# A change to a kernel

A Trainium2 kernel in raw Bass. Each change is traced through the code before it is run; then its result is given, and at the end why.

## The inputs

From the reference program:

~~~python
D_MODEL = 1024
BATCH = 1
SEQ = 256
DEPTH = 2
GRID_W = 64
CTX_LEN = 256
N_SUB = 3
D_FF = 2816
NA_HEADS = 8
NA_HEAD_DIM = 64
NA_KH = 8
NA_KW = 16
ML_HEADS = 4
ML_HEAD_DIM = 128
ML_CHUNK = 128
ROPE_THETA = 10000.0
SG_CHUNK = 128
SG_WIDTH = 2048
SG_GROUPS = 8
NA_WIDTH = NA_HEADS * NA_HEAD_DIM
ML_WIDTH = ML_HEADS * ML_HEAD_DIM
MIX_WIDTH = NA_WIDTH + ML_WIDTH
N_GATES = 4 * ML_HEADS
P_EVEN = 3 * NA_WIDTH + 4 * ML_WIDTH + N_GATES
SPLITS = (NA_WIDTH, 2 * NA_WIDTH, 3 * NA_WIDTH, 3 * NA_WIDTH + ML_WIDTH, 3 * NA_WIDTH + 2 * ML_WIDTH,
          3 * NA_WIDTH + 3 * ML_WIDTH, 3 * NA_WIDTH + 4 * ML_WIDTH)
N_EVEN = (DEPTH + 1) // 2
N_ODD = DEPTH // 2
EPS = 1e-6
HEAD_DIM = 64
BLOCK = 128
A_HEADS = 8
A_KV_HEADS = 2
WINDOW = 128
B_HEADS = 8
FOX_BIAS_INIT = 3.0
C_HEADS = 8
IDX_HEADS = 4
IDX_DIM = 64
DSA_TOPK_MAX = 256
D_HEADS = 8
MLA_Q_RANK = 256
MLA_KV_RANK = 128
MLA_NOPE = 64
MLA_ROPE = 32
MLA_V = 64
N_EXPERTS = 16
N_GROUPS = 4
TOPK_GROUPS = 1
def setup_inputs(seed=0):
    out = dict(first_inputs(seed))
    for name, value in second_inputs(seed + 1).items():
        if name != "x":
            out[name + "_2"] = value
    return out
def setup_inputs(seed=0):
    import zlib
    import numpy as np
    out = dict(_drawn_inputs(seed))
    spreads = {}
    factors = {'na_rpb': 8.0,
     'ml_head_g': 4.599,
     'sg_ln_g': 4.643,
     'sg_ln_b': 8.0,
     'even_b_f_2': 64.0,
     'even_sinks_2': 5.742,
     'odd_q_norm_2': 8.0,
     'odd_kv_norm_2': 8.0}
    for name, (base, spread) in spreads.items():
        noise = np.random.default_rng([zlib.crc32(name.encode()), seed]).standard_normal(out[name].shape)
        drawn = base * np.exp(spread * noise) if base else spread * noise
        out[name] = jnp.asarray(drawn.astype(out[name].dtype))
    for name, factor in factors.items():
        out[name] = (out[name] * factor).astype(out[name].dtype)
    return out
~~~

## The kernel

This version passes the check below. Parts that the changes do not touch are left out, as marked.

~~~python
from contextlib import ExitStack, nullcontext
import numpy as np
import concourse.bass as bass
from concourse import mybir
F32 = mybir.dt.float32
F32R = mybir.dt.float32r
I32 = mybir.dt.int32
ALU = mybir.AluOpType
ACT = mybir.ActivationFunctionType
AX = mybir.AxisListType
P = 128
D = 1024
KC = 8
T = 256
DFF = 2816
NF = 22
TILES = 16
SLAB = TILES * P
NR = 4
NB = 3
NM = 3
# ... lines 22 to 35 stand in the diff
    def then_inc(self, sem, n):
        return self
class Counting:
    def nothing(self, *a, **k):
# ... lines 40 to 47 left out
    def Else(self):
        return nullcontext()
class Lane:
# ... lines 51 to 57 stand in the diff
def bc(ap, n):
    return ap.unsqueeze(1).to_broadcast([P, n, ap.shape[-1]])
SELECTION_STEPS = 14
# ... lines 61 to 68 left out
HALF = T + 2
# ... lines 70 to 76 left out
def program(nc, dram):
    ctx = ExitStack()
    def signal(name, step=1):
        return Signal(ctx.enter_context(nc.semaphore(name)), step)
    def sb(where, name, shape, dt=F32):
        return where.enter_context(nc.sbuf_tensor(name, shape, dt))
    result = signal("s_result")
    act_out = signal("s_act_out")
    dve_out = signal("s_dve_out")
# ... lines 86 to 95 left out
    banks = [ctx.enter_context(nc.psum_tensor(f"bank{i}", [P, 512], F32)) for i in range(8)]
    bank_of = {}
# ... lines 98 to 101 left out
    hh = sb(ctx, "hh", [P, KC, HALF + W1], F32R)
    hl = sb(ctx, "hl", [P, KC, HALF + W1], F32R)
# ... lines 104 to 106 left out
    sq = sb(ctx, "sq", [P, 2, 512])
# ... lines 108 to 119 left out
    ident = const(ctx, "ident", [P, P])
    bmod = const(ctx, "bmod", [P, 2, 72])
    ng = const(ctx, "ng", [P, 7, KC])
    lng = const(ctx, "lng", [P, 8, KC])
# ... lines 124 to 165 left out
            na.bias = sb(ph, "bias", [P, 2, T])
# ... lines 167 to 245 left out
    def moe_room(l):
        q = Room()
        moes.append(q)
        with ExitStack() as ph:
# ... lines 250 to 252 left out
            q.R = [sb(ph, f"R{l}_{i}", [P, 2, 16]) for i in range(6)]
# ... lines 254 to 256 left out
            q.sm = sb(ph, f"sm{l}", [P, 8, 2])
            q.tri = const(ph, f"tri{l}", [P, P], dram["tri"])
            q.iota = const(ph, f"iota{l}", [P, T], dram["iota"].partition_broadcast(P))
# ... lines 260 to 266 stand in the diff
            q.PT = sb(ph, f"PT{l}", [P, 2 * T], F32R)
            q.gG = sb(ph, f"gG{l}", [P, 2, 4])
            q.H = sb(ph, f"mH{l}", [P, 2, 512])
# ... lines 270 to 326 left out
    NA = [("na", qb, h) for pair in range(4) for qb in range(2) for h in (2 * pair, 2 * pair + 1)]
    EV = units_of(["sw"]) + [("fo", qb, h) for half in range(2) for qb in range(2) for h in range(4 * half, 4 * half + 4)]
    OD = units_of(["la", "ds"])
# ... lines 330 to 347 left out
    def tensor_program(e):
# ... lines 349 to 352 left out
        def mm(out, lhsT, rhs, start, stop):
            return e.matmul(out, lhsT, rhs, start=start, stop=stop, skip_group_check=True)
        def claim(b, key, by, *drained):
            if b in st.drain:
                w.wait_ge(*st.drain[b])
            st.drain[b] = (by, *drained)
            bank_of[key] = b
            return banks[b]
        def bank(key, by, *drained):
# ... lines 362 to 364 left out
            return claim((st.turn - 1) % 8, key, by, *drained)
# ... lines 366 to 375 left out
        def tiles(names):
            i, at = divmod(st.tile, TILES)
# ... lines 378 to 1049 left out
        def moe(l):
            q = moes[l]
            one = q.gs[:, 1, :].rearrange("p (q g) -> p q g", q=2)
            b = claim(7, ("rank", l), dve_out, "moe", l, "rank")
            w.wait_ge(dve_out, "moe", l, "group")
            w.wait_ge(const_in[f"tri{l}"], 0)
            c = claim(4, ("count", l), dve_out, "moe", l, "most")
            mm(c[:, 0:4], ones[:], one[:, 0, :], True, False)
            mm(c[:, 0:4], ones[:], one[:, 1, :], False, True).then_inc(*result("count", l))
            mm(b[:, 0:8], q.tri[:], q.gs[:, 1, :], True, False)
            mm(b[:, 4:8], ones[:], one[:, 0, :], False, True).then_inc(*result("rank", l))
            def scatter(g, n, b0, ds=range(KC)):
                S = n // P
                for d in ds:
                    b = claim(b0 + d % 2, ("scat", l, g, d), dve_out, "moe x", l, g, d)
                    w.wait_ge(act_out, "PT", l, g)
                    w.wait_ge(dve_out, "YL", l, g, d // 4)
                    for s_ in range(S):
                        o = slice(T * s_, T * s_ + T)
                        mm(b[:, 0:T], q.YH[:, s_, P * d:P * d + P], q.PT[:, o], s_ == 0, False)
                        ins = mm(b[:, 0:T], q.YL[:, s_, P * d:P * d + P], q.PT[:, o], False, s_ == S - 1)
                    ins.then_inc(*result("scat", l, g, d))
            def gather(g, n, ds):
                w.wait_ge(act_out, "xt", l, 1, 2)
                w.wait_ge(dve_out, "pm", l, g)
# ... lines 1075 to 1103 stand in the diff
                        claim(b, ("gate", l, g, x, b), act_out, "silu m", l, g, x)
                    product(x, 0, bs, "moe a", l, g, x)
                def up(x):
                    bs = (2, 3)[0:S]
                    for b in bs:
                        claim(b, ("up", l, g, x, b), dve_out, "mH", l, g, x)
                    product(x, 1, bs, "moe b", l, g, x)
                def turn_h(x):
                    bs = (3,) if S == 1 else (2, 3)
                    for b in bs:
                        claim(b, ("turn h", l, g, x, b), dve_out, "HL", l, g, x)
                    w.wait_ge(dve_out, "mH", l, g, x)
                    for (s_, _), b in zip(blocks, bs):
                        for c in range(4):
                            ins = e.transpose(banks[b][:, P * c:P * c + P], q.H[:, s_, P * c:P * c + P], ident[:])
                    ins.then_inc(*result("turn h", l, g, x))
                def down(x, *cs):
                    for c in cs:
                        for half in range(2):
                            bs = (4 + half, 6 + half)[0:S]
                            if x == 0 and c == 0:
                                for b in bs:
                                    claim(b, ("down", l, g, b), dve_out, "YL", l, g, half)
# ... lines 1127 to 1131 left out
                def back(*ds):
                    if g:
                        scatter(g - 1, n, 6, ds)
                gate(0)
                if g == 0:
                    b = claim(6, ("spread", l), act_out, "spread", l)
# ... lines 1138 to 1150 left out
                    down(x - 1, 2, 3)
                    gate(x + 1)
                    up(x + 1)
# ... lines 1154 to 1171 stand in the diff
                gather(0, n, range(KC))
                gates(0, n)
                for g in range(4):
                    group(g, n)
                for b in range(8):
# ... lines 1177 to 1182 left out
                    else:
                        st.drain[b] = (dve_out, "YL", l, 3, b % 2)
# ... lines 1185 to 1190 left out
                for d in range(KC):
                    end_back(l, d)
                result.mark("moe", l)
# ... lines 1194 to 1205 stand in the diff
        ffn(1, 0)
        token_roots(1, dve_out, "tmp", 1, 2 * KC - 1)
        st.kept.add(bank_of["roots", 1])
# ... lines 1209 to 1220 left out
    def scalar_program(e):
# ... lines 1222 to 1224 left out
        def split_upto(n):
            while st.split < min(n, 4 * len(order)):
# ... lines 1227 to 1232 left out
                e.activation(wh[i % NB][:, o], raw[i % NR][:, o], ACT.Copy).then_inc(*slab_high(st.split + m))
                st.split += m
        def taken(n):
            for i in range(-(-st.tile // 4), -(-(st.tile + n) // 4)):
                if st.fine or i % 4 == 0:
                    split_upto(i + 4 * NB - 3 if st.fine else i + 4 * NB)
            st.tile += n
# ... lines 1240 to 1249 left out
        def square(nm, n, k, *x):
# ... lines 1251 to 1260 left out
            e.activation((sq4 if n == T else sq)[:, k % deep, :], X[:, k, 0:n], ACT.Square).then_inc(*act_out("square", nm, k))
        def fold_shift(nm, *free):
            row, shift, _ = fold_terms[nm]
# ... lines 1264 to 1266 left out
            e.activation(hh[:, :, o:o + 2], mvec(row, shift).unsqueeze(2).to_broadcast([P, KC, 2]), ACT.Copy).then_inc(*act_out("shift", nm))
        def fold(nm, k, *x):
# ... lines 1269 to 1273 left out
            e.activation(hh[:, k, o:o + T], X[:, k, 0:T], ACT.Copy, scale=g[:, k:k + 1]).then_inc(*act_out("zh", nm, k))
# ... lines 1275 to 1277 left out
        def first_mods():
# ... lines 1279 to 1285 left out
            e.activation(rs[:], banks[bank_of["roots", 0]][:], ACT.Copy).then_inc(*act_out("rs", 0))
            w.wait_ge(result, "row", KC - 1)
            for i in range(2):
                e.activation(held[:, i, :], banks[bank_of["row", i]][0:2, :], ACT.Copy).then_inc(*act_out("held", i))
        def norm(nm, terms, tmp, *h_free):
            if h_free:
                w.wait_ge(result, "h read", *h_free)
            for u in range(KC * len(terms)):
                if nm == 0:
# ... lines 1295 to 1298 left out
                    e.activation(hh[:, k, T * wi:T * wi + T], tmp[:, u % 4, :], ACT.Copy).then_inc(*act_out("hh", nm, u))
                    continue
                wi, k = divmod(u, KC)
                row, shift, _ = terms[wi]
                w.wait_ge(dve_out, "tmp", nm, u)
                e.activation(hh[:, k, T * wi:T * wi + T], tmp[:, u % 4, :], ACT.Identity,
                             bias=mvec(row, shift)[:, k:k + 1]).then_inc(*act_out("hh", nm, u))
        def ffn(u, nm):
            f = ffns[u]
            n = f.n
            for half, nf in enumerate(f.parts):
                f0 = sum(f.parts[:half])
                for i in range(f0, f0 + nf):
                    taken(2 * KC)
                    s_ = f.s[:, i % 2, 0:n]
                    if nm in fold_at:
# ... lines 1315 to 1317 left out
                        e.activation(s_, s_, ACT.Silu, bias=f.s[:, i % 2, T:T + 1]).then_inc(*act_out("silu", u, i))
# ... lines 1319 to 1326 left out
                    e.activation(f.H[:, i - f0, :], f.f[:, i % 2, 0:n], ACT.Copy).then_inc(*act_out("H", u, i))
# ... lines 1328 to 1341 left out
        def attention(name, units, a):
            for u in range(len(units) + 4):
                v = u - 2
                if 0 <= v < len(units):
# ... lines 1346 to 1350 left out
                    e.activation(a.ET[:, v % 3, 0:n], banks[2 + v % 2][:, 0:n], ACT.Copy).then_inc(*act_out("ET", name, v))
# ... lines 1352 to 1373 left out
        def mixer0():
# ... lines 1375 to 1437 left out
            def scaled_keys(n, unit):
# ... lines 1439 to 1446 left out
                e.activation(ml.KS[:, n % 3, :], X[:, 2 * ch + h // 2, o:o + P], ACT.Copy,
                             scale=ml.CC[:, col + 4:col + 5]).then_inc(*act_out("ks", n))
# ... lines 1449 to 1493 left out
        def gating_mixer():
# ... lines 1495 to 1516 left out
            def layer_norms():
                w.wait_ge(dve_out, "v mean")
                for q in range(2):
                    for half in range(2):
                        act(sq[:].rearrange("p a b -> p (a b)"), sg.v[:, q, D * half:D * half + D], ACT.Square,
                            bias=sg.st[:, q, 7:8], accum_out=sg.st[:, q, half:half + 1], key=("v square", q, half))
# ... lines 1523 to 1551 left out
        def end_norm(l):
# ... lines 1553 to 1557 left out
            for i, (d0, d1) in enumerate(TOKEN_PIECES):
                for s_ in range(2):
                    e.activation(q.Xt[:, s_, P * d0:P * d1], banks[bank_of["end xt", l, s_, i]][:, 0:P * (d1 - d0)], ACT.Identity,
                                 scale=q.rt[:, s_:s_ + 1], bias=q.rt[:, 2 + s_:3 + s_]).then_inc(*act_out("xn", l, s_, i))
            act_out.mark("moe", l)
            if l:
                for d in END_ACT:
                    w.wait_ge(result, "back", l, d)
                    e.activation(X[:, d, 0:T], banks[bank_of["back", l, d]][:, 0:T], ACT.Identity, scale=lng[:, 3, d:d + 1],
                                 bias=lng[:, 7, d:d + 1]).then_inc(*act_out("ln x", nm, d))
# ... lines 1568 to 1572 left out
        def even_mixer():
# ... lines 1574 to 1586 left out
            e.activation(ev.ch[0:8, :], ev.fr[:, 2, :], ACT.Copy).then_inc(*act_out("cum high"))
            w.wait_ge(const_in["sel8"], 0)
            e.activation(ev.sr[:], ev.s8[:], ACT.Copy).then_inc(*act_out("sel8"))
            w.wait_ge(result, "eva")
            w.wait_ge(dve_out, "root t")
            for q in range(2):
                e.activation(ev.vA[:, q, :], banks[bank_of["eva", q]][:, 0:P], ACT.Copy, scale=ev.rt[:, q:q + 1]).then_inc(*act_out("eva", q))
# ... lines 1594 to 1599 left out
            for q in range(2):
                e.activation(ev.vB[:, q, :], banks[bank_of["evb", q]][:], ACT.Copy, scale=ev.rt[:, q:q + 1]).then_inc(*act_out("evb", q))
            attend(1)
            def turned(i):
                w.wait_ge(result, "turn", "ev", i)
                e.activation(hh[:, 2 * i:2 * i + 2, T:2 * T], banks[bank_of["turn", "ev", i]][:].rearrange("p (c t) -> p c t", c=2),
                             ACT.Copy).then_inc(*act_out("turn h", "ev", i))
# ... lines 1607 to 1638 left out
        def odd_mixer():
# ... lines 1640 to 1646 left out
            def high():
                for k in range(3):
                    w.wait_ge(dve_out, "oc", k)
                    e.activation(od.ch[:, k, :], od.cq[:, k, :], ACT.Copy).then_inc(*act_out("och", k))
            def p(chunks, key, dst, scale=1.0, m0=0, pumps=False, units=(0, 0), middle=None):
                for m in range(m0, m0 + chunks):
# ... lines 1653 to 1662 left out
                    for out, r in dst(m):
                        e.activation(out, banks[bank_of[key, m]][r, 0:T], ACT.Copy, scale=scale).then_inc(*act_out(key, m))
# ... lines 1665 to 1682 left out
            def q_part(m):
# ... lines 1684 to 1686 left out
                for out, r in [(od.qr[:, m - 4, :], slice(0, P))] if m > 3 else [(od.qz[0:64, hd, :], half_rows(hd)) for hd in (2 * m, 2 * m + 1)]:
                    e.activation(out, b[r, 0:T], ACT.Copy, scale=float(96.0 ** -0.5)).then_inc(*act_out("uq", m))
# ... lines 1689 to 1691 left out
            for m in range(4):
                taken(1)
                w.wait_ge(result, "ukvk", m)
                for hd in (2 * m, 2 * m + 1):
                    e.activation(od.kz[0:64, hd, :], banks[bank_of["ukvk", m]][half_rows(hd), 0:T], ACT.Copy).then_inc(*act_out("ukvk", m))
# ... lines 1697 to 1700 left out
            for q in range(2):
                e.activation(od.vD[:, q, :], banks[bank_of["ovd", q]][:], ACT.Copy).then_inc(*act_out("ovd", q))
# ... lines 1703 to 1707 left out
            def turned(i):
                w.wait_ge(result, "turn", "od", i)
                e.activation(hh[:, 2 * i:2 * i + 2, T:2 * T], banks[bank_of["turn", "od", i]][:].rearrange("p (c t) -> p c t", c=2),
                             ACT.Copy).then_inc(*act_out("turn h", "od", i))
# ... lines 1712 to 1722 left out
        def moe(l, *before):
# ... lines 1724 to 1731 left out
            e.activation(q.R[0][:], q.lg[:], ACT.Sigmoid).then_inc(*act_out("aff", l))
            w.wait_ge(dve_out, "mean rs", l)
            w.wait_ge(result, "xt", l, KC - 1)
            w.wait_ge(dve_out, "stats", l, 2)
            for i in range(3):
                d0, d1 = TOKEN_PIECES[i]
                for s_ in range(2):
                    e.activation(q.Xt[:, s_, P * d0:P * d1], banks[bank_of["xt", l, s_, i]][:, 0:P * (d1 - d0)], ACT.Identity,
                                 scale=q.rt[:, s_:s_ + 1], bias=q.rt[:, 2 + s_:3 + s_]).then_inc(*act_out("xt", l, s_, i))
            def gather(g, n, ds):
                w.wait_ge(result, "h read", *(("moe", l, g - 1) if g else ("wo0", "wo1")[l:l + 1]))
                def high(d):
                    w.wait_ge(act_out, "xe t", l, g, d)
                    e.activation(hh[:, d, 0:n], sq4[:, d % 4, 0:n], ACT.Copy).then_inc(*act_out("xe", l, g, d))
                for d in ds:
                    w.wait_ge(result, "xe", l, g, d)
                    if g or d > 3:
                        w.wait_ge(dve_out, "xe l", l, *((g, d - 4) if d > 3 else (g - 1, d + 4)))
                    e.activation(sq4[:, d % 4, 0:n], banks[bank_of["xe", l, g, d]][:, 0:n], ACT.Identity,
                                 scale=lng[:, 2 * l, d:d + 1], bias=lng[:, 4 + 2 * l, d:d + 1]).then_inc(*act_out("xe t", l, g, d))
# ... lines 1752 to 1763 stand in the diff
                    if x:
                        w.wait_ge(dve_out, "mH", l, g, x - 1)
                    for s_, last, _ in blocks:
                        b = banks[x % 2 if S == 1 else s_]
                        ended(e.activation(q.s[:, s_, :], b[:], ACT.Silu), last, "silu m", l, g, x)
                def turn_h(x):
# ... lines 1770 to 1772 left out
                    for s_, last, c in blocks:
                        o = banks[3 if S == 1 else 2 + s_][:].rearrange("p (c t) -> p c t", c=4)
                        ended(e.activation(q.HH[:, x % 2, :, c], o, ACT.Copy), last, "HH", l, g, x)
                gate(0)
                if g == 0:
                    w.wait_ge(result, "spread", l)
                    e.activation(rs[:], banks[bank_of["spread", l]][:], ACT.Copy).then_inc(*act_out("spread", l))
# ... lines 1780 to 1807 stand in the diff
                    w.wait_ge(result, "down", l, g, 3, 3, half)
                    for s_, last, _ in blocks:
                        ended(e.activation(q.YH[:, s_, o], banks[4 + 2 * s_ + half][:], ACT.Copy), last, "YH", l, g, half)
                if g == 3:
                    taken(2 * KC)
            def groups(n):
                gather(0, n, range(KC))
                for g in range(4):
                    group(g, n)
# ... lines 1817 to 1827 stand in the diff
        norm(0, [(0, 0, 1), (2, 0, 1)], ffns[1].tmp)
        split_upto(8)
        w.wait_ge(cb_in, 0)
# ... lines 1831 to 1853 left out
    def vector_program(e):
# ... lines 1855 to 1858 left out
        def split_upto(n):
            while st.split < min(n, 4 * len(order)):
# ... lines 1861 to 1864 left out
                e.tensor_tensor(wl[i % NB][:, o], raw[i % NR][:, o], wh[i % NB][:, o].bitcast(F32), ALU.subtract).then_inc(*slab_low(st.split + m))
# ... lines 1866 to 1868 left out
        def taken(n):
            for i in range(-(-st.tile // 4), -(-(st.tile + n) // 4)):
                if st.upto and i % 4 == 0:
                    mod_blocks(st.upto(st.slab))
                    st.slab += 1
                if st.fine or i % 4 == 0:
                    split_upto(i + 4 * NB - 3 if st.fine else i + 4 * NB)
            st.tile += n
# ... lines 1877 to 1882 left out
        def mod_blocks(upto):
            while st.block < upto:
# ... lines 1885 to 1890 left out
                src, at = mod_ring(n), KC * term + m
                for who in reversed(range(both(g))):
# ... lines 1893 to 1897 left out
                    e.tensor_tensor_reduce(out, src, cB[n >= EARLY][:, who, :], 1.0, bmod[:, l, at:at + 1], ALU.mult, ALU.add,
                                           MV[:, l if who == 0 else 2, at:at + 1]).then_inc(*dve_out("block", n, who))
# ... lines 1900 to 1903 left out
        def inv_root(nm, n, scale, eps):
# ... lines 1905 to 1907 left out
            e.tensor_scalar(rs[:, 0:n], b[:, 0:n], scale, eps, ALU.mult, ALU.add).then_inc(*dve_out("mean", nm))
# ... lines 1909 to 1911 left out
        def token_inverse(nm):
# ... lines 1913 to 1916 left out
            w.wait_ge(const_in["ident"], 0)
# ... lines 1918 to 1951 left out
        def fold_begin(nm):
# ... lines 1953 to 1955 left out
            row, shift, scale = fold_terms[nm]
            o = fold_at[nm] + T
            behind()
            e.scalar_tensor_tensor(GV[:, 0, :], mvec(row, scale), 1.0, ng[:, nm, :], ALU.add, ALU.mult).then_inc(*dve_out("gv", nm, 0))
            w.wait_ge(act_out, "shift", nm)
            e.tensor_tensor(hl[:, :, o:o + 2], mvec(row, shift).unsqueeze(2).to_broadcast([P, KC, 2]), hh[:, :, o:o + 2].bitcast(F32),
                            ALU.subtract).then_inc(*dve_out("shift", nm))
        def fold(nm, k):
# ... lines 1964 to 1966 left out
            e.scalar_tensor_tensor(hl[:, k, o:o + T], X[:, k, 0:T], g[:, k:k + 1], hh[:, k, o:o + T].bitcast(F32), ALU.mult,
                                   ALU.subtract).then_inc(*dve_out("zl", nm, k))
# ... lines 1969 to 1978 left out
        def first_norm(terms, tmp):
            w.wait_ge(dve_out, "gv", 0, len(terms) - 1)
            for k in range(KC + 1):
                if k < KC:
                    w.wait_ge(dve_out, "xr", k)
                    for wi, (row, shift, _) in enumerate(terms):
                        u = 2 * k + wi
                        if k >= 2:
                            w.wait_ge(dve_out, "hl", 0, u - 4)
                        e.tensor_scalar(tmp[:, u % 4, :], ffns[1].xr[:, k, T * wi:T * wi + T], GV[:, wi, k:k + 1],
                                        mvec(row, shift)[:, k:k + 1], ALU.mult, ALU.add).then_inc(*dve_out("tmp", 0, u))
                if k:
                    o = 2 * ((k - 1) % 2)
                    w.wait_ge(act_out, "hh", 0, 2 * k - 1)
                    e.tensor_tensor(hl[:, k - 1, 0:2 * T], tmp[:, o:o + 2, :].rearrange("p a t -> p (a t)"), hh[:, k - 1, 0:2 * T].bitcast(F32),
                                    ALU.subtract).then_inc(*dve_out("hl", 0, 2 * k - 2))
# ... lines 1995 to 1997 left out
        def norm(nm, g, terms, n, tmp):
# ... lines 1999 to 2010 left out
            for u in range(U + 1):
# ... lines 2012 to 2022 left out
                if u:
                    wi, k = divmod(u - 1, KC)
                    c = slice(T * wi, T * wi + T)
                    row, shift, _ = terms[wi]
# ... lines 2027 to 2125 left out
        def residual(name, d, scale=None, o=0):
# ... lines 2127 to 2596 left out
        def odd_mixer():
# ... lines 2598 to 2669 left out
            def turned(i):
                w.wait_ge(act_out, "turn h", "od", i)
                e.tensor_tensor(hl[:, 2 * i:2 * i + 2, T:2 * T], banks[bank_of["turn", "od", i]][:].rearrange("p (c t) -> p c t", c=2),
                                hh[:, 2 * i:2 * i + 2, T:2 * T].bitcast(F32), ALU.subtract).then_inc(*dve_out("turn l", "od", i))
# ... lines 2674 to 2692 left out
        def moe(l, *before):
# ... lines 2694 to 2758 left out
            w.wait_ge(result, "count", l)
            step(e.tensor_reduce(q.most[:], banks[bank_of["count", l]][0:1, 0:4], AX.X, ALU.max), "most")
# ... lines 2761 to 2765 left out
            def places(*gs):
                for g in gs:
                    for t in range(2):
                        e.tensor_scalar(q.Pm[:, g, t, :], q.iota[:], q.rank[:, t, g:g + 1], one[:, t, g:g + 1],
                                        ALU.is_equal, ALU.mult).then_inc(*dve_out("pm", l, g))
# ... lines 2771 to 2783 left out
            def scatter(g, b0, ds=range(KC)):
                for d in ds:
# ... lines 2786 to 2791 left out
                                           ALU.add).then_inc(*dve_out("moe x", l, g, d))
            def gather(g, n, ds):
                for d in ds:
# ... lines 2795 to 2800 stand in the diff
                behind()
                e.tensor_copy(q.gG[:, 0:S, :], banks[3][:, 0:4 * S].rearrange("p (s x) -> p s x", x=4)).then_inc(*dve_out("ge", l, g))
            def group(g, n):
                S = n // P
                blocks = [(s_, s_ == S - 1, slice(P * s_, P * s_ + P)) for s_ in range(S)]
                def ended(ins, last, *key):
                    if last:
                        ins.then_inc(*dve_out(*key))
# ... lines 2809 to 2814 stand in the diff
                    w.wait_ge(dve_out, "ge", l, g)
                    w.wait_ge(act_out, "silu m", l, g, x)
                    if x:
                        w.wait_ge(result, "turn h", l, g, x - 1)
                    for s_, last, _ in blocks:
                        ended(e.scalar_tensor_tensor(q.H[:, s_, :], q.s[:, s_, :], q.gG[:, s_, x:x + 1], banks[2 + s_][:],
                                                     ALU.mult, ALU.mult), last, "mH", l, g, x)
                def turn_h(x):
                    w.wait_ge(act_out, "HH", l, g, x)
                    for s_, last, c in blocks:
                        o = banks[3 if S == 1 else 2 + s_][:].rearrange("p (c t) -> p c t", c=4)
                        ended(e.tensor_tensor(q.HL[:, x % 2, :, c], o, q.HH[:, x % 2, :, c].bitcast(F32), ALU.subtract), last, "HL", l, g, x)
# ... lines 2827 to 2829 left out
                back(2, 3)
                taken(4 * KC)
                back(4, 5)
# ... lines 2833 to 2854 stand in the diff
                    o = slice(512 * half, 512 * half + 512)
                    w.wait_ge(act_out, "YH", l, g, half)
                    for s_, last, _ in blocks:
                        ended(e.tensor_tensor(q.YL[:, s_, o], banks[4 + 2 * s_ + half][:], q.YH[:, s_, o].bitcast(F32), ALU.subtract),
                              last, "YL", l, g, half)
            def groups(n):
                gather(0, n, range(KC))
                gates(0, n)
                e.tensor_tensor(rs[:].rearrange("p (b t) -> p b t", b=4), bc(ident[:], 4), q.rt[:].unsqueeze(2).to_broadcast([P, 4, P]),
# ... lines 2864 to 2869 left out
                        end_stats(l, 0, d - 5)
                end_stats(l, 1, 0, 1)
                end_stats(l, 2, 0, 1)
# ... lines 2873 to 2883 stand in the diff
        norm(0, 0, [(0, 0, 1), (2, 0, 1)], 2 * T, ffns[1].tmp)
        st.upto = early_upto
        ffn(1, 0)
# ... lines 2887 to 2906 left out
    def pool_program(e):
# ... lines 2908 to 2925 left out
        def sloped(name, a, u, dist):
            _, qb, h = (EV if name == "ev" else OD)[u]
# ... lines 2928 to 2949 left out
        def bias(u):
            _, qb, h = NA[u]
            if u >= 2:
                w.wait_ge(pool_out, "bias sum", u - 2)
            e.dma_start(na.bias[:, u % 2, :], dram["nabias"][:, h, qb, :]).then_inc(*bias_in[u % 2](u))
# ... lines 2955 to 2957 left out
        for u in range(16):
# ... lines 2959 to 2962 left out
            e.tensor_tensor(na.added[:, u % 2, 0:T], na.bias[:, u % 2, :], na.mask[:, NA[u][1], :],
                            ALU.add).then_inc(*pool_out("bias sum", u))
# ... lines 2965 to 2979 left out
        w.wait_ge(dve_out, "hl", 4, KC - 1)
# ... lines 2981 to 2995 left out
        for u in range(16, 32):
            _, qb, h = EV[u]
# ... lines 2998 to 3001 left out
        for l, before in ((0, "even phase"), (1, "odd phase")):
# ... lines 3003 to 3027 left out
            w.wait_ge(const_in["lng"], 0)
            for m, i, key in ((q.wg, 2 * l, "wg"), (q.wb, 4 + 2 * l, "wb")):
                w.wait_ge(pool_out)
                e.tensor_tensor(m[:], q.rw[:], lng[:, i, :].unsqueeze(2).to_broadcast([P, KC, 16]), ALU.mult).then_inc(*pool_out(key, l))
# ... lines 3032 to 3038 left out
            for d in range(KC):
# ... lines 3040 to 3045 left out
                e.tensor_scalar(x, x, lng[:, 2 * l, d:d + 1], lng[:, 4 + 2 * l, d:d + 1], ALU.mult, ALU.add).then_inc(*pool_out("ln x", l, d))
# ... lines 3047 to 3075 left out
        s.count = 0
    block = ctx.enter_context(nc.Block())
    @block.sync
    def _(e):
        sync_program(e)
    @block.gpsimd
    def _(e):
        pool_program(e)
    @block.scalar
    def _(e):
        scalar_program(e)
    @block.vector
    def _(e):
        vector_program(e)
    @block.tensor
    def _(e):
# ... lines 3092 to 3095 left out
def shape_constants():
# ... lines 3097 to 3132 left out
    def blocks(a):
# ... lines 3134 to 3243 left out
~~~

## The check

Each version is built for the chip and then run in the instruction-level simulator with its race detector on. The run must end, and the outputs must be finite and agree with the reference within bounds. A version can fail by a data race, a semaphore race, a deadlock, NaN or inf, wrong values, a read of memory that it has not written, or a refusal by the build. The simulator fills memory that was never written with NaN and refuses most reads of bytes that still belong to an earlier tile.

## Change 1, to the kernel above

~~~diff
--- before.py
+++ after.py
@@ -22,14 +22,19 @@
 BIG = 1e30
 ALPHA = float(4 ** 0.25)
 class Signal:
+    arm = None
     def __init__(self, sem, step=1):
         self.sem, self.step, self.count, self.at = sem, step, 0, {}
     def __call__(self, *key):
-        self.count += self.step
-        self.at[key] = self.count
-        return self.sem, self.step
+        return self.times(1, *key)
     def mark(self, *key):
-        self.at[key] = self.count
+        self.at[key] = self.at[Signal.arm, key] = self.count
+    def times(self, n, *key):
+        self.count += n * self.step
+        self.mark(*key)
+        return self.sem, n * self.step
+    def value(self, key):
+        return self.at.get((Signal.arm, key), self.at.get(key))
 class Room:
     pass
 class Counted:
@@ -51,7 +56,7 @@
     def __init__(self, e):
         self.e, self.heard, self.counting = e, {}, isinstance(e, Counting)
     def wait_ge(self, signal, *key):
-        n = signal.count if not key else signal.at.get(key, 0) if self.counting else signal.at[key]
+        n = signal.count if not key else signal.value(key) or 0 if self.counting else signal.value(key)
         if self.heard.get(signal, 0) < n:
             self.heard[signal] = n
             self.e.wait_ge(signal.sem, n)
@@ -260,7 +265,7 @@
             q.rank = sb(ph, f"rank{l}", [P, 2, 4])
             q.most = sb(ph, f"most{l}", [1, 1])
             q.flag = sb(ph, f"flag{l}", [1, 1], I32)
-            q.Pm = sb(ph, f"Pm{l}", [P, 4, 2, T])
+            q.Pm = sb(ph, f"Pm{l}", [P, 4, 2, T], F32R)
             q.Xt = sb(ph, f"Xt{l}", [P, 2, D])
             q.YH = sb(ph, f"YH{l}", [P, 2, D], F32R)
             q.YL = sb(ph, f"YL{l}", [P, 2, D], F32R)
@@ -1075,29 +1080,46 @@
                 for d in ds:
                     b = claim(d % 2, ("xe", l, g, d), act_out, "xe t", l, g, d)
                     for s_ in range(2):
-                        ins = mm(b[:, 0:n], q.Xt[:, s_, P * d:P * d + P], q.Pm[:, g, s_, 0:n], s_ == 0, s_ == 1)
+                        ins = mm(b[:, 0:n], q.Xt[:, s_, P * d:P * d + P], q.Pm[:, g, s_, 0:n].bitcast(F32), s_ == 0, s_ == 1)
                     ins.then_inc(*result("xe", l, g, d))
+            def gather_rest(*ds):
+                w.wait_ge(dve_out, "token low", l, 1)
+                w.wait_ge(dve_out, "pm", l, 3)
+                for d in ds:
+                    b = claim(d % 2, ("xe", l, 1, d), act_out, "xe t", l, 1, d)
+                    out, c = b[:, 0:3 * P].rearrange("p (g n) -> p g n", g=3), slice(P * d, P * d + P)
+                    for s_ in range(2):
+                        mm(out, q.YH[:, s_, c], q.Pm[:, 1:4, s_, 0:P], s_ == 0, False)
+                        ins = mm(out, q.YL[:, s_, c], q.Pm[:, 1:4, s_, 0:P], False, s_ == 1)
+                    ins.then_inc(*result.times(3, "xe", l, 1, d))
             def gates(g, n):
                 b = claim(3, ("ge", l, g), dve_out, "ge", l, g)
                 w.wait_ge(dve_out, "gates", l)
                 for s_ in range(n // P):
                     for t in range(2):
-                        ins = mm(b[:, 4 * s_:4 * s_ + 4], q.Pm[:, g, t, P * s_:P * s_ + P], q.R[5][:, t, 4 * g:4 * g + 4], t == 0, t == 1)
+                        ins = mm(b[:, 4 * s_:4 * s_ + 4], q.Pm[:, g, t, P * s_:P * s_ + P].bitcast(F32), q.R[5][:, t, 4 * g:4 * g + 4], t == 0, t == 1)
                 ins.then_inc(*result("ge", l, g))
             def places(g, n):
                 b = claim(2, ("pt", l, g), act_out, "PT", l, g)
                 for s_ in range(n // P):
                     for t in range(2):
-                        ins = e.transpose(b[:, T * s_ + P * t:T * s_ + P * t + P], q.Pm[:, g, t, P * s_:P * s_ + P], ident[:])
+                        ins = e.transpose(b[:, T * s_ + P * t:T * s_ + P * t + P], q.Pm[:, g, t, P * s_:P * s_ + P].bitcast(F32), ident[:])
                 ins.then_inc(*result("pt", l, g))
             def group(g, n):
                 S = n // P
+                at = P * g if n == P else 0
                 blocks = [(s_, slice(P * s_, P * s_ + P)) for s_ in range(S)]
+                tokens = [slice(at + P * s_, at + P * s_ + P) for s_ in range(S)]
                 def product(x, o, bs, *key):
                     for k in range(KC):
-                        w.wait_ge(dve_out, "xe l", l, g, k)
+                        w.wait_ge(dve_out, "xe l", l, min(g, 1) if n == P else g, k)
                         wmov([("mgu", l, 4 * g + x, o, c, k) for c in range(4)], [banks[b][:] for b in bs],
-                             [hh[:, k, c] for _, c in blocks], [hl[:, k, c] for _, c in blocks], k == 0, k == KC - 1, *key)
+                             [hh[:, k, c] for c in tokens], [hl[:, k, c] for c in tokens], k == 0, k == KC - 1, *key)
+                def ahead(*ds):
+                    if n == T and g < 3:
+                        gather(g + 1, n, ds)
+                    if n == P and g == 0:
+                        gather_rest(*ds)
                 def gate(x):
                     bs = (x % 2,) if S == 1 else (0, 1)
                     for b in bs:
@@ -1154,18 +1176,15 @@
                 result.mark("h read", "moe", l, g)
                 down(2, 0, 1)
                 turn_h(3)
-                if g < 3:
-                    gather(g + 1, n, (0, 1))
+                ahead(0, 1)
                 down(2, 2, 3)
-                if g < 3:
-                    gather(g + 1, n, (2, 3))
+                ahead(2, 3)
                 down(3, 0, 1)
-                if g < 3:
-                    gather(g + 1, n, (4, 5))
+                ahead(4, 5)
                 down(3, 2)
                 places(g, n)
+                ahead(6, 7)
                 if g < 3:
-                    gather(g + 1, n, (6, 7))
                     gates(g + 1, n)
                 down(3, 3)
             def groups(n):
@@ -1194,12 +1213,15 @@
             w.wait_ge(dve_out, "flag", l)
             was = (result.count, dict(w.heard), dict(st.drain), st.tile, len(order), st.turn)
             with e.If(e.value_load(q.flag[0:1, 0:1], min_val=0, max_val=1) == 0):
+                Signal.arm = P
                 groups(P)
             now, heard = result.count, w.heard
             result.count, w.heard, st.drain, st.tile, st.turn = was[0], dict(was[1]), dict(was[2]), was[3], was[5]
             del order[was[4]:]
             with e.Else():
+                Signal.arm = T
                 groups(T)
+            Signal.arm = None
             assert result.count == now
             w.heard = {s: min(n, heard[s]) for s, n in w.heard.items() if s in heard}
         first_mods()
@@ -1752,12 +1774,34 @@
                     if d > ds[0]:
                         high(d - 1)
                 high(ds[-1])
+            def token_high():
+                for s_ in range(2):
+                    w.wait_ge(act_out, "xt", l, s_, 2)
+                    e.activation(q.YH[:, s_, :], q.Xt[:, s_, :], ACT.Copy).then_inc(*act_out("token high", l, s_))
+            def gather_rest(*ds):
+                def high(d):
+                    w.wait_ge(act_out, "xe t", l, 1, d)
+                    e.activation(hh[:, d, P:4 * P], sq[:, d % 2, 0:3 * P], ACT.Copy).then_inc(*act_out.times(3 if d < KC - 1 else 1, "xe", l, 1, d))
+                for d in ds:
+                    w.wait_ge(result, "xe", l, 1, d)
+                    if d > 1:
+                        w.wait_ge(dve_out, "xe l", l, 1, d - 2)
+                    e.activation(sq[:, d % 2, 0:3 * P], banks[bank_of["xe", l, 1, d]][:, 0:3 * P], ACT.Identity,
+                                 scale=lng[:, 2 * l, d:d + 1], bias=lng[:, 4 + 2 * l, d:d + 1]).then_inc(*act_out.times(3, "xe t", l, 1, d))
+                    if d > ds[0]:
+                        high(d - 1)
+                high(ds[-1])
             def group(g, n):
                 S = n // P
                 blocks = [(s_, s_ == S - 1, slice(P * s_, P * s_ + P)) for s_ in range(S)]
                 def ended(ins, last, *key):
                     if last:
                         ins.then_inc(*act_out(*key))
+                def ahead(*ds):
+                    if n == T and g < 3:
+                        gather(g + 1, n, ds)
+                    if n == P and g == 0:
+                        gather_rest(*ds)
                 def gate(x):
                     taken(4 * KC)
                     w.wait_ge(result, "moe a", l, g, x)
@@ -1780,28 +1824,29 @@
                 taken(4 * KC)
                 gate(1)
                 turn_h(0)
+                if n == P and g == 0:
+                    token_high()
                 taken(4 * KC)
                 for x in range(1, 4):
                     taken(2 * KC)
                     turn_h(x)
-                    if x == 3 and g < 3:
-                        gather(g + 1, n, (0, 1))
+                    if x == 3:
+                        ahead(0, 1)
                     taken(2 * KC)
                     if x < 3:
                         gate(x + 1)
                         taken(4 * KC)
+                ahead(2, 3)
+                taken(2 * KC)
+                ahead(4, 5)
                 if g < 3:
-                    gather(g + 1, n, (2, 3))
-                taken(2 * KC)
-                if g < 3:
-                    gather(g + 1, n, (4, 5))
                     taken(KC)
                 w.wait_ge(result, "pt", l, g)
                 if g:
                     w.wait_ge(result, "scat", l, g - 1, KC - 1)
                 e.activation(q.PT[:, 0:S * T], banks[2][:, 0:S * T], ACT.Copy).then_inc(*act_out("PT", l, g))
+                ahead(6, 7)
                 if g < 3:
-                    gather(g + 1, n, (6, 7))
                     taken(KC)
                 for half in range(2):
                     o = slice(512 * half, 512 * half + 512)
@@ -1817,11 +1862,14 @@
             w.wait_ge(dve_out, "flag", l)
             was = (act_out.count, slab_high.count, dict(w.heard), st.tile, st.split)
             with e.If(e.value_load(q.flag[0:1, 0:1], min_val=0, max_val=1) == 0):
+                Signal.arm = P
                 groups(P)
             now, heard = (act_out.count, slab_high.count), w.heard
             act_out.count, slab_high.count, w.heard, st.tile, st.split = was[0], was[1], dict(was[2]), was[3], was[4]
             with e.Else():
+                Signal.arm = T
                 groups(T)
+            Signal.arm = None
             assert now == (act_out.count, slab_high.count)
             w.heard = {s: min(n, heard[s]) for s, n in w.heard.items() if s in heard}
         first_mods()
@@ -2795,6 +2843,16 @@
                     w.wait_ge(act_out, "xe", l, g, d)
                     e.tensor_tensor(hl[:, d, 0:n], sq4[:, d % 4, 0:n], hh[:, d, 0:n].bitcast(F32),
                                     ALU.subtract).then_inc(*dve_out("xe l", l, g, d))
+            def token_low():
+                for s_ in range(2):
+                    w.wait_ge(act_out, "token high", l, s_)
+                    e.tensor_tensor(q.YL[:, s_, :], q.Xt[:, s_, :], q.YH[:, s_, :].bitcast(F32),
+                                    ALU.subtract).then_inc(*dve_out("token low", l, s_))
+            def gather_rest(*ds):
+                for d in ds:
+                    w.wait_ge(act_out, "xe", l, 1, d)
+                    e.tensor_tensor(hl[:, d, P:4 * P], sq[:, d % 2, 0:3 * P], hh[:, d, P:4 * P].bitcast(F32),
+                                    ALU.subtract).then_inc(*dve_out.times(3 if d < KC - 1 else 1, "xe l", l, 1, d))
             def gates(g, n):
                 S = n // P
                 w.wait_ge(result, "ge", l, g)
@@ -2809,6 +2867,11 @@
                 def back(*ds):
                     if g:
                         scatter(g - 1, 6, ds)
+                def ahead(*ds):
+                    if n == T and g < 3:
+                        gather(g + 1, n, ds)
+                    if n == P and g == 0:
+                        gather_rest(*ds)
                 def up(x):
                     taken(4 * KC)
                     w.wait_ge(result, "moe b", l, g, x)
@@ -2833,22 +2896,24 @@
                 turn_h(0)
                 up(1)
                 back(6, 7)
+                if n == P and g == 0:
+                    token_low()
                 for x in range(1, 4):
                     taken(2 * KC)
                     turn_h(x)
-                    if x == 3 and g < 3:
-                        gather(g + 1, n, (0, 1))
+                    if x == 3:
+                        ahead(0, 1)
                     taken(2 * KC)
                     if x < 3:
                         taken(4 * KC)
                         up(x + 1)
+                ahead(2, 3)
+                taken(2 * KC)
+                ahead(4, 5)
                 if g < 3:
-                    gather(g + 1, n, (2, 3))
-                taken(2 * KC)
+                    taken(KC)
+                ahead(6, 7)
                 if g < 3:
-                    gather(g + 1, n, (4, 5))
-                    taken(KC)
-                    gather(g + 1, n, (6, 7))
                     gates(g + 1, n)
                     taken(KC)
                 for half in range(2):
@@ -2873,11 +2938,14 @@
                 end_norm(l)
             was = (dve_out.count, slab_low.count, dict(w.heard), st.tile, st.split)
             with e.If(e.value_load(q.flag[0:1, 0:1], min_val=0, max_val=1) == 0):
+                Signal.arm = P
                 groups(P)
             now, heard = (dve_out.count, slab_low.count), w.heard
             dve_out.count, slab_low.count, w.heard, st.tile, st.split = was[0], was[1], dict(was[2]), was[3], was[4]
             with e.Else():
+                Signal.arm = T
                 groups(T)
+            Signal.arm = None
             assert now == (dve_out.count, slab_low.count)
             w.heard = {s: min(n, heard[s]) for s, n in w.heard.items() if s in heard}
         first_mods()
~~~

### Trace

1. Hunks in order.
 - `Signal` gains `arm`, `times(n)` and `value`; `mark` stores a key plainly and under the arm. `Lane.wait_ge` looks up through `value`.
 - `q.Pm` becomes F32R with unchanged size.
 - PE: three uses of `Pm` get `.bitcast(F32)`; new `gather_rest` (banks 0/1, `YH`, `YL`, `Pm[:, 1:4]`); `product` reads columns `tokens`; `ahead` chooses between gathers; arms are set around the two branches.
 - ACT: `token_high` writes `YH`; `gather_rest` writes `sq` and `hh[:, d, P:4P]`; `ahead`; arms.
 - DVE: `token_low` writes `YL`; `gather_rest` writes `hl[:, d, P:4P]`; `ahead`; arms.

2. Do the totals agree, as `assert now == ...` demands? T arm, groups 1 to 3: 3 x 8 = 24 `xe` on `result`. P arm: `result.times(3, ...)` for 8 values of d, also 24. ACT in T: 24 "xe t" plus 24 "xe". In P: 8 x 3 = 24 "xe t"; "xe" is 7 x 3 + 1 = 22, plus 2 "token high", giving 24. DVE in T: 24 "xe l". In P: 22 plus 2 "token low" is 24. All three asserts hold.

3. Can a wait inside one arm take the other arm's number? `value` returns `at[(arm, key)]` first, then the plain key. In P, "xe l", l, 1, k has its own P entry. Keys for g = 2 and 3 exist only in T, so a P wait on them would silently get T's count. `product` uses `min(g, 1) if n == P`, and `gather` runs in P only through `gather(0, n, range(KC))`. No printed P wait names "xe", "xe t" or "xe l" of groups 2 or 3. Keys from before the branch, such as "xt", were marked under None and fall through to the plain entry.

4. What about waits after the branch on keys marked inside? They receive T's number. In P the 24 counts come in group 0, while in T the last 8 come at the end of group 2. From group 3 on the counts coincide in both arms, so "YL", l, 3 and `result.mark("moe", l)` are the same numbers. The weight ring is only `NB = 3` slabs deep and group 3 takes far more tiles than that, so a later ring wait should name a group 3 slab; the ring wait lines themselves are left out. The conditional in `wait_ge` parses as `(value or 0) if counting else value`, as intended.

5. `YH` and `YL` now hold the tokens first and the outputs later. Who orders the reuse in group 0? ACT `token_high` waits `act_out "xt", l, s_, 2`; pieces are issued with i outer, so for each s_ pieces 0 and 1 have lower counts. DVE `token_low` waits "token high", reads `Xt` and `YH`, writes `YL`. PE `gather_rest` waits "token low", l, 1, which carries ACT's writes of both halves. The final write of `YH` waits `result "down", l, g, 3, 3, half`. PE issues `ahead(6, 7)` before `down(3, 3)`, and the Trainium skill's TensorE page has matmuls start and complete in program order, so the reads are finished. `YL` is then rewritten only after "YH". Scatter reads nothing at g = 0, because `back` has `if g`. Group 0's use is closed.

6. Banks. `gather_rest` for d = 0 claims bank 0, whose drain in S == 1 is "silu m" of x = 2; d = 1 claims bank 1 after x = 3. d = 2 waits ACT's "xe t", l, 1, 0; d = 7 waits d = 5. Group 1's `gate(0)` claims bank 0 after "xe t", l, 1, 6. Output is 3 x 128 = 384 fp32 = 1536 bytes, within a 2 KiB bank. The start flag comes once, on s_ = 0 with `YH`; the three others accumulate over the same columns. The bank's old data is not needed.

7. `sq` is the staging buffer; `sq4` is taken as its four 256-column view, its definition being left out. For d = 0 and 1 there is no DVE wait in `gather_rest`. Could DVE still be reading group 0's `sq4`? ACT's `gate(1..3)` waited `dve_out "mH", l, 0, x - 1`. DVE issues mH after its eight "xe l" of group 0 in a strict FIFO queue and its count is higher, so those reads are over. d = 2 waits "xe l", l, 1, 0; d = 7 waits d = 5. `high(d)` waits its own "xe t" before reading.

8. Does that make a cycle? ACT call (2, 3): d = 3 needs DVE "xe l" 1, which needs ACT "xe" 1, issued by `high(ds[-1])` of call (0, 1). DVE issues its (0, 1) call in x == 3 and needs nothing later from ACT. PE's d = 2 needs "xe t" 0, and ACT needs `result` xe 0. PE waits for `token_low`, which follows `up(1)`; that needs `gate(1)` on ACT, issued before `token_high`. Acyclic.

9. `hh` and `hl` columns 128 to 511. Width at least 512 is shown by `norm`, which writes `T * wi + T`. Group 0 reads only 0:128 in P. Earlier PE reads of 256:512 ended long before: ACT has already waited on group 0's turn results, and DVE's write waits on ACT. Groups 1, 2, 3 read 128:256, 256:384, 384:512, each after "xe l", l, 1, k. Nothing printed rewrites those columns between. Could next-norm shift columns at `o:o + 2` (`fold_at[nm] + T`) have been set before the branch and be overwritten here? The call sites are left out; no printed line shows it.

10. Operands. `YH`, `YL` and `Pm` are all F32R for the four matmuls; the moving pattern is [128, 3, 128], partition in dim 0, 384 columns. `Pm` holds a comparison times a 0/1 flag, so rounding loses nothing, and `YH + YL` retains the token value to two pieces. The plain fp32 users bitcast back. "pm", l, 3 is waited already in group 0; DVE's `places` calls are in left-out lines, so their position cannot be confirmed, though no printed line of DVE's `group` issues them.

11. Increments of 3 on compute instructions: the Trainium skill's overview says compute semaphores increment by 1, stated next to the 16 of DMA. Waits are all `>=` with single-engine producers, so a jump of 3 meets every threshold correctly. Whether the builder accepts a count of 3 is not shown by any printed line; this remains the build risk.

12. Tile order. ACT's and DVE's `taken` calls keep their number and order for g < 3 and g = 3, so the slab splits stay where they were. PE keeps `places`, the last gather, `gates`, `down(3, 3)`.

13. Weighing: no race, stale read or cycle was found. The riskiest new access is PE's read of `YH`/`YL` as tokens before they are overwritten with outputs, closed by the "token low" wait and by the "down", 3, 3 wait ahead of ACT's rewrite. The residual doubts are the increment of 3, the fold columns and the unseen `places` calls. The forecast is a pass.

Verdict before the run: it passes the check (chance of passing: 80 in 100).

### Result

The version passed the check. It also gave the right result on a Trainium2 chip.

## Why change 1 passed

A near version failed with a data race:

~~~text
PsumBankConflict: PSUM bank conflict (core 0): PE WRITE(bank3) and the earlier DVE READ(bank3) both use PSUM bank 3, partitions 0-31, and nothing orders them: the earlier instruction is DVE instruction #1634 and engine PE is only synchronized with DVE instructions through #1630.
Prior Instruction I-8638 : DVE TensorTensor out=[dt.float32r@HL0_set+1024:[[2048, 128], [256, 4], [1, 128]]] in=[dt.float32@bank3_set:[[512, 128], [1, 512]], dt.float32@HH0_set+1024:[[2048, 128], [256, 4], [1, 128]]] op=AluOpType.subtract  update:S[s_dve_out]++1
[cut]
~~~

From that version to this one (the hunks that bear on the fault; one other is left out):

~~~diff
--- before.py
+++ after.py
@@ -23,16 +23,17 @@
 ALPHA = float(4 ** 0.25)
 class Signal:
+    arm = None
     def __init__(self, sem, step=1):
         self.sem, self.step, self.count, self.at = sem, step, 0, {}
     def __call__(self, *key):
-        self.count += self.step
-        self.at[key] = self.count
-        return self.sem, self.step
+        return self.times(1, *key)
     def mark(self, *key):
-        self.at[key] = self.count
+        self.at[key] = self.at[Signal.arm, key] = self.count
     def times(self, n, *key):
         self.count += n * self.step
-        self.at[key] = self.count
+        self.mark(*key)
         return self.sem, n * self.step
+    def value(self, key):
+        return self.at.get((Signal.arm, key), self.at.get(key))
 class Room:
     pass
@@ -56,5 +57,5 @@
         self.e, self.heard, self.counting = e, {}, isinstance(e, Counting)
     def wait_ge(self, signal, *key):
-        n = signal.count if not key else signal.at.get(key, 0) if self.counting else signal.at[key]
+        n = signal.count if not key else signal.value(key) or 0 if self.counting else signal.value(key)
         if self.heard.get(signal, 0) < n:
             self.heard[signal] = n
@@ -1213,4 +1214,5 @@
             was = (result.count, dict(w.heard), dict(st.drain), st.tile, len(order), st.turn)
             with e.If(e.value_load(q.flag[0:1, 0:1], min_val=0, max_val=1) == 0):
+                Signal.arm = P
                 groups(P)
             now, heard = result.count, w.heard
@@ -1218,5 +1220,7 @@
             del order[was[4]:]
             with e.Else():
+                Signal.arm = T
                 groups(T)
+            Signal.arm = None
             assert result.count == now
             w.heard = {s: min(n, heard[s]) for s, n in w.heard.items() if s in heard}
@@ -2932,9 +2939,12 @@
             was = (dve_out.count, slab_low.count, dict(w.heard), st.tile, st.split)
             with e.If(e.value_load(q.flag[0:1, 0:1], min_val=0, max_val=1) == 0):
+                Signal.arm = P
                 groups(P)
             now, heard = (dve_out.count, slab_low.count), w.heard
             dve_out.count, slab_low.count, w.heard, st.tile, st.split = was[0], was[1], dict(was[2]), was[3], was[4]
             with e.Else():
+                Signal.arm = T
                 groups(T)
+            Signal.arm = None
             assert now == (dve_out.count, slab_low.count)
             w.heard = {s: min(n, heard[s]) for s, n in w.heard.items() if s in heard}
~~~

The easiest thing to break is a wait inside the P arm. `ahead`, `token_low` and the triple increments keep the arm totals equal (24 `result`, 48 `act_out`, 24 `dve_out` for the altered signals), but not the counts in between. `token_low` adds two `dve_out` counts in group 0 that T lacks there; `gather_rest` then adds 22 where T's group 0 adds 8.

In the near version `self.at[key] = self.count` held one number per key, and the T arm, traced second, overwrote P's. DVE's P wait on ("HH", l, 0, 1), which comes after `token_high`'s two `act_out` counts, then asked for T's smaller number.

The message fits. Its DVE subtract reads bank3 and writes `HL0_set+1024` in four runs of 128. T's block on bank 3 takes columns 128 to 255 and would start at 1152 for odd x (128 for even), so this is the P arm, with odd x. PE claimed bank 3 again while synchronized only through #1630, and the reader is #1634. The group is not printed; group 0, two counts short, is likely.

Here `mark` also stores `self.at[Signal.arm, key]`, `value` looks it up first, and the PE, ACT and DVE programs set `Signal.arm` in each branch. The PSUM skill page gives the rule: engines sharing a bank and quadrant must be ordered.

The trace in hindsight. The forecast was right. Step 3 decided it: `value` returns the arm's own number first, which is what the near version lacked. Steps 2 and 4 show equal totals and unequal counts in between, but the trace never joins these to a wait such as "HH", and step 13 names the `YH`/`YL` reuse as riskiest instead.

Steps 4, 9 and 10 rested on left-out lines: the ring waits, the fold columns and the `places` calls. The pass settles these for the simulated run, and the build accepted step 11's increments of 3. The right result on the chip is separate evidence.

To carry over. When two runtime branches share semaphores and one moves or adds increments inside its branch, check each wait's number in its own branch, not only that the totals agree at the end.
